# A change to a kernel

A Trainium2 kernel in raw Bass. Each change is traced through the code before it is run; then its result is given, and at the end why.

## The inputs

From the reference program:

~~~python
D_MODEL = 1024
BATCH = 1
SEQ = 256
DEPTH = 1
FOX_HEADS = 8
FOX_HEAD_DIM = 64
FOX_WIDTH = FOX_HEADS * FOX_HEAD_DIM
RET_HEADS = 4
RET_HEAD_DIM = 128
RET_WIDTH = RET_HEADS * RET_HEAD_DIM
MIX_WIDTH = FOX_WIDTH + RET_WIDTH
D_FF = 4 * D_MODEL
Q_BLOCK = 128
RET_CHUNK = 128
ROPE_BASE = 10000.0
EPS = 1e-6
N_MOD = 6
IN_COLS = 4 * FOX_WIDTH + FOX_HEADS + 4 * RET_WIDTH
DEPTH_2 = 2
NSA_HEADS = 8
NSA_KV_GROUPS = 2
NSA_HPG = NSA_HEADS // NSA_KV_GROUPS
NSA_HEAD_DIM = 64
NSA_WIDTH = NSA_HEADS * NSA_HEAD_DIM
NSA_KV_WIDTH = NSA_KV_GROUPS * NSA_HEAD_DIM
NSA_N_KV = 6
CMP_BLOCK = 32
CMP_STRIDE = 16
SEL_BLOCK = 64
SEL_TOP_N = 16
WINDOW = 512
NSA_QBLOCK = 64
POOL_WINDOWS = (2, 4, 8, 16)
POOL_GROUPS = len(POOL_WINDOWS)
POOL_WIDTH = D_MODEL - NSA_WIDTH
POOL_GROUP_DIM = POOL_WIDTH // POOL_GROUPS
A_IN = NSA_WIDTH + NSA_N_KV * NSA_KV_WIDTH + 3 * NSA_HEADS + POOL_WIDTH
GLA_HEADS = 4
GLA_KEY_WIDTH = D_MODEL // 2
GLA_VAL_WIDTH = D_MODEL
GLA_GATE_RANK = 16
def setup_inputs(seed=0):
    out = dict(first_inputs(seed))
    for name, value in second_inputs(seed + 1).items():
        if name != "x":
            out[name + "_2"] = value
    return out
def setup_inputs(seed=0):
    import zlib
    import numpy as np
    out = dict(_drawn_inputs(seed))
    spreads = {}
    factors = {'q_norm_gain': 8.0,
     'k_norm_gain': 8.0,
     'fox_out_gain': 8.0,
     'ret_out_gain': 7.239,
     'a_cmp_pos_2': 7.672,
     'a_cmp_b1_2': 54.69,
     'c_gate_b_2': 5.543}
    for name, (base, spread) in spreads.items():
        noise = np.random.default_rng([zlib.crc32(name.encode()), seed]).standard_normal(out[name].shape)
        drawn = base * np.exp(spread * noise) if base else spread * noise
        out[name] = __import__('jax').numpy.asarray(drawn.astype(out[name].dtype))
    for name, factor in factors.items():
        out[name] = (out[name] * factor).astype(out[name].dtype)
    return out
~~~

## The kernel

This version passes the check below. Parts that the changes do not touch are left out, as marked.

~~~python
from contextlib import ExitStack
import concourse.bass as bass
from concourse import mybir
F32 = mybir.dt.float32
F32R = mybir.dt.float32r
BF16 = mybir.dt.bfloat16
ACT = mybir.ActivationFunctionType
ALU = mybir.AluOpType
AX = mybir.AxisListType.X
P = 128
D = 1024
S = 256
NT = S // P
KC = D // P
# ... lines 15 to 20 left out
RAW = 6
SPL = 6
LEAD = 3
BLK = 4
KPT = 2
# ... lines 26 to 30 left out
W_IN = [0, 512, 1024, 1536, 2056, 2568, 3080, 3592]
# ... lines 32 to 35 left out
T_IN = 0
T_OUT = T_IN + BLK * len(W_IN)
T_MLP0 = T_OUT + 2 * BLK
T_AIN = T_MLP0 + MLP_TILES
T_AOUT = T_AIN + BLK * len(A_IN)
T_MLP1 = T_AOUT + 2 * BLK
T_CIN = T_MLP1 + MLP_TILES
# ... lines 43 to 57 stand in the diff
    return seq
RAW_SEQ = raw_plan()
W_AT = [r for r, (kind, n) in enumerate(RAW_SEQ) if kind == "w"]
ADA_AT = [r for r, (kind, n) in enumerate(RAW_SEQ) if kind == "ada"]
def raw_of(s):
# ... lines 63 to 70 stand in the diff
C_SBUF = C_MIX + 512
C_TRC, C_SUF, C_IND, C_CAU = C_MIX, C_MIX + 128, C_MIX + 256, C_MIX + 258
C_GLA = 386
# ... lines 74 to 76 left out
def constants():
# ... lines 78 to 83 left out
    c[:, C_TRI:C_TRI + P] = s <= t
    c[:, C_TRI + P:C_TRI + 2 * P] = 1.0
# ... lines 86 to 118 left out
def block_program(nc, dram, out):
    with ExitStack() as ctx:
        def sb(name, shape, dt=F32):
            return ctx.enter_context(nc.sbuf_tensor(name, shape, dt))
        def sem(name):
            return ctx.enter_context(nc.semaphore(name))
# ... lines 125 to 128 left out
        hT_hi = sb("hT_hi", [P, KC, S], F32R)
        hT_lo = sb("hT_lo", [P, KC, S], F32R)
        acc = sb("acc", [P, 6 * D])
        rows = sb("rows", [P, 2, D])
        proj = sb("proj", [P, NT, 3072])
        qT = sb("qT", [P, 2 * D])
# ... lines 135 to 140 left out
        cst = sb("cst", [P, C_SBUF])
# ... lines 142 to 147 left out
        cvec = sb("cvec", [P, 4, KC])
# ... lines 149 to 155 left out
        rstd = sb("rstd", [P, 80])
# ... lines 157 to 166 left out
        PJ = ctx.enter_context(nc.psum_tensor("PJ", [P, 4, 512], F32))
        AT = ctx.enter_context(nc.psum_tensor("AT", [P, 4, 512], F32))
# ... lines 169 to 171 left out
        raw_done = sem("raw_done")
        w_used = sem("w_used")
# ... lines 174 to 177 left out
        acc_zero, ld_bada, ld_bada2 = sem("acc_zero"), sem("ld_bada"), sem("ld_bada2")
        exp_c = sem("exp_c")
        cast_done = sem("cast_done")
        mod_mm, mod_row = sem("mod_mm"), sem("mod_row")
# ... lines 182 to 184 left out
        src_ready = sem("src_ready")
        tr_done, hThi_done, hTlo_done = sem("tr_done"), sem("hThi_done"), sem("hTlo_done")
# ... lines 187 to 212 left out
        def bank(pb, t):
            return PJ[:, 2 * (pb % 2) + t, :]
        B_IN, B_OUT = 0, 8
# ... lines 216 to 227 left out
        S_N1, S_FQ, S_FK, S_FO, S_RO, S_N2, S_LN, S_GO = 0, 2, 18, 34, 50, 58, 62, 70
# ... lines 229 to 232 left out
        NSA_O = (3, 0)
        PV_DONE = [(2, 6), (14, 18)]
        def rows_of(t):
# ... lines 236 to 242 stand in the diff
                return AT[:, 2 * j + t, :]
            return AT[:, 2 * t + j, :]
        u4 = lambda a: a[:, :, :].rearrange("p a (b s) -> p (a b) s", b=2)
        def split_dst(n, j):
            if n in (1, 7) and j == 0:
                return u4(uhi), u4(ulo)
            return hT_hi[:, 4 * j:4 * j + 4, :], hT_lo[:, 4 * j:4 * j + 4, :]
# ... lines 250 to 253 left out
        raw_slot = lambda r: raw[:, r % RAW, :]
        block = ctx.enter_context(nc.Block())
        @block.sync
        def _(sp):
            def fetch(r, src, view=None):
                if r >= RAW:
                    sp.wait_ge(raw_done, r - RAW + 1)
                dst = raw_slot(r)
                sp.dma_start(dst if view is None else view(dst), src).then_inc(raw_full[r % RAW], 16)
            def fetch_w(s, src, view=None):
                fetch(raw_of(s), src, view)
                r = raw_of(s) + 1
                while r < len(RAW_SEQ) and RAW_SEQ[r][0] == "ada":
                    fetch_ada(r)
# ... lines 268 to 276 stand in the diff
            def fetch_block(w, s0, col, n=512):
                for i in range(BLK):
                    fetch_w(s0 + i, *proj_tile(w, i * KPT * P, col, n))
            def fetch_out(w, s0, row0):
                q = 0
                for half in range(2):
                    for h in range(2):
                        for i in range(2):
                            fetch_w(s0 + q, *proj_tile(w, (row0 + 512 * half) % D + i * KPT * P, 512 * h))
                            q += 1
            w1_view = lambda d: d.rearrange("p (k n) -> p k n", k=4)
            def fetch_mlp(w1, w2, s0):
                at = lambda v, n: bass.ds(v, n) if not isinstance(v, int) else slice(v, v + n)
                def up(j, half):
                    src = w1[half * 512:(half + 1) * 512, at(j * FFB, FFB)]
# ... lines 292 to 296 left out
                for k, f in enumerate([up(0, 0), up(0, 1), up(1, 0), up(1, 1), down(0, 0), down(0, 1), up(2, 0), up(2, 1)]):
                    fetch_w(s0 + k, *f)
                with sp.Fori(0, TURNS) as i:
                    for q in range(TURN):
                        for k, (src, view) in enumerate(steps(i * TURN + q)):
                            r = raw_of(s0 + 8 + 4 * q + k)
                            sp.wait_ge(raw_done, i * (4 * TURN) + (r - RAW + 1))
                            dst = raw_slot(r)
                            sp.dma_start(dst if view is None else view(dst), src).then_inc(raw_full[r % RAW], 16)
# ... lines 306 to 314 stand in the diff
            for b, (col, n) in enumerate(A_IN):
                fetch_block(dram["a_w_in_2"][0], T_AIN + BLK * b, col, n)
            fetch_out(dram["a_w_out_2"][0], T_AOUT, 512)
            fetch_mlp(dram["mlp_w1_2"][0], dram["mlp_w2_2"][0], T_MLP1)
            for b, col in enumerate(C_IN):
                fetch_block(dram["c_w_in_2"][0], T_CIN + BLK * b, col)
            fetch_out(dram["c_w_out_2"][0], T_COUT, 0)
            fetch_mlp(dram["mlp_w1_2"][1], dram["mlp_w2_2"][1], T_MLP2)
            for t in range(NT):
                for j in range(2):
                    sp.wait_ge(src_ready, units(9) + 2 * t + j + 1)
# ... lines 326 to 329 left out
        def _(pool):
# ... lines 331 to 338 left out
            nc.gpsimd.memset(acc[:, 0:2 * D], 0.0).then_inc(acc_zero, 1)
            pool.wait_ge(acc_zero, 1)
            pool.dma_start(acc[0:1, 0:2 * D], dram["b_ada"][:, 0:2 * D]).then_inc(ld_bada, 16)
            nc.gpsimd.memset(acc[:, 2 * D:], 0.0).then_inc(acc_zero, 1)
            pool.wait_ge(acc_zero, 2)
            pool.dma_start(acc[0:1, 2 * D:], dram["b_ada"][:, 2 * D:]).then_inc(ld_bada2, 16)
# ... lines 345 to 350 left out
            pool.wait_ge(tr_done, units(1))
            pool.wait_ge(acc_zero, 4)
            nc.gpsimd.memset(qT[64:P, :], 0.0).then_inc(acc_zero, 1)
            pool.wait_ge(acc_zero, 5)
            pool.dma_start(qT[64:72, :], dram["sel_c"]).then_inc(ld_sel, 16)
# ... lines 356 to 363 left out
            pool.wait_ge(src_ready, units(2))
            pool.dma_start(tab[:, :], dram["bands_c"]).then_inc(ld_tab, 16)
            def load_ln(n):
                g, b = (("ln1_g_2", "ln1_b_2"), ("ln2_g_2", "ln2_b_2"))[n % 2]
                bcast(rows[:, 0, :], dram[g][n // 2]).then_inc(ld_row, 16)
                bcast(rows[:, 1, :], dram[b][n // 2]).then_inc(ld_row, 16)
# ... lines 370 to 372 left out
            pool.wait_ge(src_ready, units(4))
# ... lines 374 to 381 left out
            bcast(acc[:, GB:GB + 512], dram["c_gate_b_2"][0]).then_inc(ld_gla, 16)
            bcast(acc[:, NG:NG + 256], dram["c_norm_g_2"][0]).then_inc(ld_gla, 16)
            pool.dma_start(acc[0:16, GW2:GW2 + 512], dram["c_gate_w2_2"][0]).then_inc(ld_gla, 16)
            pool.dma_start(cst[:, C_MIX:C_MIX + C_GLA], dram["const_c"][:, C_SBUF:]).then_inc(ld_gla, 16)
# ... lines 386 to 389 left out
            pool.wait_ge(src_ready, units(6))
# ... lines 391 to 393 left out
            pool.wait_ge(src_ready, units(7))
# ... lines 395 to 399 left out
            pool.wait_ge(src_ready, units(9))
# ... lines 401 to 404 left out
        def _(act):
            order = [0]
            def link(ins):
                order[0] += 1
                ins.then_inc(aseq, 1)
                act.wait_ge(aseq, order[0])
            nxt = [0]
            def hi_to(s1):
                while nxt[0] <= s1:
                    s = nxt[0]
                    r = raw_of(s)
                    act.wait_ge(raw_full[r % RAW], 16 * (r // RAW + 1))
                    if s >= SPL:
                        act.wait_ge(w_used, s - SPL + 1)
                    nc.scalar.activation(whi[:, s % SPL, :], raw_slot(r), ACT.Copy).then_inc(hi_done, 1)
                    nxt[0] += 1
# ... lines 421 to 425 left out
            def quarter_hi(n, q):
                t, j = QUARTERS[n][q]
                act.wait_ge(tr_done, units(n) + q + 1)
                if n in T_LAST and in_hT(n, j):
                    act.wait_ge(w_used, T_LAST[n])
                nc.scalar.activation(split_dst(n, j)[0][:, :, rows_of(t)],
                                     tr_bank(n, t, j).rearrange("p (c s) -> p c s", c=4),
                                     ACT.Copy).then_inc(hThi_done, 1)
            def mod_row_out(n):
                for j in range(2):
                    act.wait_ge(mod_mm, 2 * n + 2)
# ... lines 437 to 451 left out
            def mlp(m, s0):
                j0 = m * MLP_STEPS
                def hi(k, i):
                    s, r = s0 + k, raw_of(s0 + k)
                    act.wait_ge(raw_full[r % RAW], i * (4 * TURN // RAW * 16) + 16 * (r // RAW + 1))
                    act.wait_ge(w_used, i * (4 * TURN) + (s - SPL + 1))
                    nc.scalar.activation(whi[:, s % SPL, :], raw_slot(r), ACT.Copy).then_inc(hi_done, 1)
                def relu(j, i=None):
# ... lines 460 to 462 left out
                    act.wait_ge(w_used, at(used, 4 * TURN))
# ... lines 464 to 470 left out
                for t in range(NT):
# ... lines 472 to 475 left out
                    else:
                        act.wait_ge(w_used, s0 + 2)
# ... lines 478 to 491 left out
                hi_to(s0 + MLP_TILES - 1)
                relu(MLP_STEPS - 1)
            act.dma_start(cvec[:, 0, :], dram["c"].rearrange("a (k p) -> p (a k)", p=P),
# ... lines 495 to 497 left out
            act.dma_start(cst[:, 0:C_MIX], dram["const_c"][:, 0:C_MIX]).then_inc(ld_cst, 16)
            act.wait_ge(ld_c, 16)
            nc.scalar.activation(cvec[:, 1, :], cvec[:, 0, :], ACT.Exp, scale=-1.0).then_inc(exp_c, 1)
            act.wait_ge(ld_x, 16 * NT)
            for t in range(NT):
                nc.scalar.activation(kT[:, t * D:(t + 1) * D], x[:, t, :], ACT.Square,
                                     accum_out=stat[:, S_N1 + t:S_N1 + t + 1]).then_inc(sq_done, 1)
# ... lines 505 to 511 stand in the diff
            act.dma_start(qkgain[:, 0:1], dram["q_norm_gain"].rearrange("a d -> d a"),
# ... lines 513 to 522 stand in the diff
            act.dma_start(cst[:, C_MIX:], dram["const_c"][:, C_MIX:C_SBUF]).then_inc(ld_cst, 16)
            act.dma_start(fgain, dram["fox_out_gain"].rearrange("a h d -> a (h d)").broadcast_to(
                [P, 512])).then_inc(ld_sm, 16)
# ... lines 526 to 535 left out
                          allow_slow_non_contiguous=True).then_inc(ld_sm, 16)
            def ff_logs():
                act.wait_ge(ff_abs, 1)
# ... lines 539 to 545 stand in the diff
                    nc.scalar.activation(sc[:, t, :], bank(b, t), ACT.Square).then_inc(sq_done, 1)
            def minus_cum():
                act.wait_ge(cum_mm, 1)
# ... lines 549 to 552 left out
            def heads_out(f):
                t, j = (f // 2) % 2, f % 2
                act.wait_ge(hd_tr, f + 1)
                if f == 0:
                    act.wait_ge(cast_done, 3)
                dst = (qT if f < 4 else kT)[0:64, :].rearrange("d (h s) -> d h s", h=8)
                gain = qkgain[:, 2:3] if f < 4 else qkgain[:, 1:2]
                nc.scalar.activation(dst[:, 4 * j:4 * j + 4, rows_of(t)],
                                     AT[0:64, 2 + f % 2, :].rearrange("d (h s) -> d h s", h=4), ACT.Copy,
                                     scale=gain).then_inc(hd_done, 1)
            def block_out(pb, s_end, col, n=512, scale=1.0):
                act.wait_ge(w_used, s_end)
# ... lines 565 to 582 left out
            def turned_out(f):
                t = f % 2
                act.wait_ge(src_ready, units(1) + 2)
                act.wait_ge(rt_tr, f + 1)
                nc.scalar.activation(rows[:, f // 2, :].rearrange("d (h s) -> d h s", h=4)[:, :, rows_of(t)],
# ... lines 588 to 591 left out
                act.wait_ge(sc_free, 6 + t)
                nc.scalar.activation(sc[:, 0, :], AT[:, 2 + t, :], ACT.Square).then_inc(sq_done, 1)
            def gates_ln(b, col):
# ... lines 595 to 603 stand in the diff
                15: [lambda: exps(4), lambda: gates_ln(3, OG)], 16: [lambda: exps(5)],
                17: [lambda: gate_sig(0, proj[:, 0, OG:OG + 512]), lambda: gate_sig(1, proj[:, 1, OG:OG + 512])],
                18: [lambda: fox_squares(1)],
                21: [lambda: turned_out(0), lambda: turned_out(1)],
                22: [lambda: quarter_hi(1, 0), lambda: quarter_hi(1, 1), lambda: mod_row_out(2)],
                25: [lambda: turned_out(2), lambda: turned_out(3)],
                27: [lambda: block_out(6, T_IN + 28, RV)],
# ... lines 611 to 614 left out
            tiles(T_OUT, T_OUT + 4, {
                0: [lambda: gate_sig(2, proj[:, 0, RG:RG + 512]), lambda: gate_sig(3, proj[:, 1, RG:RG + 512])],
                1: [lambda: mod_row_out(4)], 2: [lambda: quarter_hi(1, 2), lambda: quarter_hi(1, 3)],
# ... lines 618 to 667 left out
            def u_out():
                act.wait_ge(w_used, T_AIN + 16)
                for t in range(NT):
                    nc.scalar.activation(proj[:, t, N_U:N_U + 512], bank(B_AIN + 3, t), ACT.Copy).then_inc(bank_free[1], 1)
# ... lines 672 to 681 left out
            def nsa_hi(t):
                act.wait_ge(at_pv, PV_DONE[1][t])
                act.wait_ge(cv_mm, 1)
                act.wait_ge(w_used, T_AOUT)
# ... lines 686 to 750 left out
            def r_ln(j):
                act.wait_ge(w_used, T_CIN + 20 + 4 * j)
# ... lines 753 to 767 left out
            tiles(T_COUT, T_COUT + 4, {
                0: [lambda: r_sig(1)], 2: [lambda: quarter_hi(7, 2), lambda: quarter_hi(7, 3)],
            })
            hi_to(T_MLP2 + 1)
            for q in range(4):
                quarter_hi(8, q)
                hi_to(T_MLP2 + 3) if q == 1 else None
            mlp(2, T_MLP2)
        @block.vector
        def _(dve):
            order = [0]
            def link(ins):
                order[0] += 1
# ... lines 781 to 792 stand in the diff
                    if kind == "w":
                        dve.wait_ge(hi_done, n + 1)
                        tt(wlo[:, n % SPL, :], raw_slot(r), whi[:, n % SPL, :].bitcast(F32),
                           ALU.subtract).then_inc(raw_done, 1)
                    else:
# ... lines 798 to 805 stand in the diff
                    lo_to(s + LEAD)
                    for step in after.get(s - s0, ()):
                        step()
            def quarter_lo(n, q):
                t, j = QUARTERS[n][q]
                dve.wait_ge(hThi_done, units(n) + q + 1)
                hi, lo = split_dst(n, j)
                tt(lo[:, :, rows_of(t)], tr_bank(n, t, j).rearrange("p (c s) -> p c s", c=4),
                   hi[:, :, rows_of(t)].bitcast(F32), ALU.subtract).then_inc(hTlo_done, 1)
            asked = [0]
            def rstd_wait():
                asked[0] += 1
                dve.wait_ge(rstd_ready, asked[0])
            def variance(col, n, width, eps=EPS):
                ts(stat[:, col:col + n], stat[:, col:col + n], 1.0 / width, eps, ALU.mult, ALU.add).then_inc(var_ready, 1)
            mod = lambda i: acc[:, i * D:(i + 1) * D]
            half = lambda j: slice(512 * j, 512 * (j + 1))
            def product_wait(pb, t, h, s_end):
                if t == 0:
                    dve.wait_ge(prod_done, 2 * PROD[pb] + h + 1)
                else:
                    dve.wait_ge(w_used, s_end[h])
# ... lines 828 to 835 left out
            def ln_half(n, pb, t, h, s_end):
                product_wait(pb, t, h, s_end)
                xs = x[:, t, half(h)]
                stt(xs, xs, ALPHA, bank(pb + h, t), ALU.mult, ALU.add).then_inc(bank_free[(pb + h) % 2], 1)
                dve.wait_ge(bank_free[(pb + h) % 2], 2 * ((pb + h) // 2) + t + 1)
                link(nc.vector.bn_stats(bn[:, t, 6 * h:6 * h + 6], xs))
            def ln_end(n, t, between=None):
                c = S_LN + 2 * n + t
                link(nc.vector.bn_aggr(bn[:, t, 12:14], bn[:, t, 0:12].rearrange("p (a b) -> p a b", a=2)))
                ts(stat[:, c:c + 1], bn[:, t, 13:14], LN_EPS, None, ALU.add).then_inc(var_ready, 1)
                dve.wait_ge(ld_row, 32 * (n + 1))
                for j in range(2):
                    xs = x[:, t, half(j)]
                    link(stt(xs, xs, bn[:, t, 12:13], rows[:, 0, half(j)], ALU.subtract, ALU.mult))
                    rstd_wait() if j == 0 else None
                    stt(xs, xs, rstd[:, c:c + 1], rows[:, 1, half(j)], ALU.mult, ALU.add).then_inc(src_ready, 1)
# ... lines 852 to 862 left out
            def gate_min(k, z, e):
                dve.wait_ge(gt_ln, k + 1)
                return stt(e, z, 0.0, e, ALU.min, ALU.subtract).then_inc(gt_min, 1)
            def mlp(m, s0):
                j0 = m * MLP_STEPS
                def lo(k, i):
                    s, r = s0 + k, raw_of(s0 + k)
                    dve.wait_ge(hi_done, i * (4 * TURN) + (s + 1))
                    tt(wlo[:, s % SPL, :], raw_slot(r), whi[:, s % SPL, :].bitcast(F32), ALU.subtract)\
                        .then_inc(raw_done, 1)
# ... lines 873 to 888 left out
                lo_to(s0 + 7)
# ... lines 890 to 895 left out
                nxt[0] = raw_of(s0 + MLP_TILES - 8)
                lo_to(s0 + MLP_TILES - 5)
                square(MLP_STEPS - 2)
                lo_to(s0 + MLP_TILES - 1)
                square(MLP_STEPS - 1)
            dve.wait_ge(exp_c, 1)
            link(ts(cvec[:, 1, :], cvec[:, 1, :], 1.0, None, ALU.add))
# ... lines 903 to 932 stand in the diff
            def ff_start():
                dve.wait_ge(ff_mm, 1)
                lf2 = lambda k: lf[:, k, :].rearrange("p (t h) -> p t h", t=NT)
                link(tt(lf2(0), AT[:, 0, 0:16].rearrange("p (t h) -> p t h", t=NT),
                        bfor[:, :].unsqueeze(1).broadcast_to([P, NT, 8]), ALU.add))
                stt(lf[:, 1, :], lf[:, 0, :], -1.0, lf[:, 0, :], ALU.mult, ALU.max).then_inc(ff_abs, 1)
            def ff_end():
                dve.wait_ge(ff_ln, 1)
                stt(lf[:, 4, :], lf[:, 0, :], 0.0, lf[:, 3, :], ALU.min, ALU.subtract).then_inc(ff_done, 1)
            def head_norm(b, col, sq0):
                for t in range(NT):
                    c = col + 8 * t
                    dve.wait_ge(sq_done, sq0 + t + 1)
                    ins = nc.vector.tensor_reduce(stat[:, c:c + 8], heads8(sc[:, t, :]), AX, ALU.add)
                    ins.then_inc(sc_free, 1)
                    dve.wait_ge(sc_free, 2 * b + t + 1)
                    variance(c, 8, 64)
                for t in range(NT):
                    c = col + 8 * t
                    rstd_wait()
                    tt(heads8(proj[:, t, FQ + 512 * b:FQ + 512 * (b + 1)]), heads8(bank(b, t)),
                       wide(rstd[:, c:c + 8], 64), ALU.mult).then_inc(qk_norm, 1)
                    dve.wait_ge(qk_norm, 2 * b + t + 1)
                    dve.nop().then_inc(bank_free[b % 2], 1)
            def cum_rows():
# ... lines 958 to 986 left out
            def fox_final(t):
                rstd_wait()
# ... lines 989 to 993 left out
                tt(o, o, proj[:, t, OG:OG + 512], ALU.mult).then_inc(src_ready, 1)
# ... lines 995 to 999 left out
            def rotate(b, dst, k):
                dve.wait_ge(w_used, T_IN + BLK * (b + 1))
# ... lines 1002 to 1021 left out
            def ret_norm():
# ... lines 1023 to 1025 left out
                for t in range(NT):
                    rstd_wait()
                    link(tt(proj[:, t, FK:FK + 512].rearrange("p (h d) -> p h d", h=4),
                            AT[:, 2 + t, :].rearrange("p (h d) -> p h d", h=4),
                            wide(rstd[:, S_RO + 4 * t:S_RO + 4 * t + 4], P), ALU.mult))
                    link(tt(proj[:, t, FK:FK + 512], proj[:, t, FK:FK + 512], rgain, ALU.mult))
            def ret_gates():
                for t in range(NT):
                    o = proj[:, t, FK:FK + 512]
                    gate_min(2 + t, bank(7, t), proj[:, t, RG:RG + 512])
                    tt(o, o, bank(7, t), ALU.mult).then_inc(bank_free[1], 1)
            def ret_final():
                for t in range(NT):
                    o = proj[:, t, FK:FK + 512]
                    dve.wait_ge(bank_free[1], 2 * 3 + t + 1)
# ... lines 1041 to 1048 stand in the diff
                     lambda: squares_summed(7, S_FO, 8, 64, 5)],
                15: [lambda: probs_out(3), lambda: maxima(4), out_gates],
                16: [lambda: probs_out(4), lambda: maxima(5), lambda: fox_final(0)],
# ... lines 1052 to 1061 left out
            lo_to(T_MLP0 + 1)
# ... lines 1063 to 1069 left out
            def norm2_end(t, between=None):
# ... lines 1071 to 1075 left out
                rstd_wait()
                dve.wait_ge(mod_row, 6)
                for j in range(2):
                    h = qT[:, t * D + 512 * j:t * D + 512 * (j + 1)]
                    stt(h, h, rstd[:, c:c + 1], mod(3)[:, half(j)], ALU.mult, ALU.add).then_inc(src_ready, 1)
# ... lines 1081 to 1092 left out
            for t in range(NT):
                for h in range(2):
                    add_gated(B_MLP0, t, h, (T_AIN, T_AIN), mod(5)).then_inc(src_ready, 1)
# ... lines 1096 to 1123 left out
            def compressed_out():
                dve.wait_ge(c2_mm, 1)
                nc.vector.tensor_copy(gel[:, 0, 0:30], AT[0:64, 0, 64:94]).then_inc(c2_done, 1)
                tt(proj[0:HC, 0, VCB:VCB + 512].rearrange("r (h d) -> r h d", h=8),
                   AT[0:HC, 0, 96:160].unsqueeze(1).broadcast_to([HC, 8, 64]),
                   cst[0:HC, C_HM:C_HM + 8].unsqueeze(2).broadcast_to([HC, 8, 64]), ALU.mult).then_inc(c2_done, 1)
# ... lines 1130 to 1165 left out
            def nsa_lo(t):
                dve.wait_ge(on_hi, t + 1)
                tt(hT_lo[:, 0:4, rows_of(t)], AT[:, NSA_O[t], :].rearrange("p (c s) -> p c s", c=4),
                   hT_hi[:, 0:4, rows_of(t)].bitcast(F32), ALU.subtract).then_inc(on_lo, 1)
# ... lines 1170 to 1212 left out
            def gla_abs():
                for t in range(NT):
                    dve.wait_ge(z_mm, t + 1)
                    link(tt(la(t), AT[:, 2 + t, :], acc[:, GB:GB + 512], ALU.add))
                    stt(prT[:, t, :], la(t), -1.0, la(t), ALU.mult, ALU.max).then_inc(z_abs, 1)
            def gla_log():
                for t in range(NT):
                    dve.wait_ge(z_ln, t + 1)
                    stt(la(t), la(t), 0.0, prT[:, t, :], ALU.min, ALU.subtract).then_inc(loga_done, 1)
# ... lines 1222 to 1229 left out
            def gla_causal():
                for t in range(NT):
                    dve.wait_ge(ga_mm, t + 1)
                    tt(prT[:, t, :].rearrange("p (h s) -> p h s", h=4),
                       AT[:, 2 + t, :].rearrange("p (h s) -> p h s", h=4),
                       cst[:, C_CAU:C_CAU + P].unsqueeze(1).broadcast_to([P, 4, P]), ALU.mult).then_inc(ga_done, 1)
# ... lines 1236 to 1249 left out
            def gla_norm(t):
# ... lines 1251 to 1257 left out
                rstd_wait()
# ... lines 1259 to 1266 left out
            def r_logit(j):
                for t in range(NT):
                    o = proj[:, t, half(j)]
                    tt(o, o, bank(B_CIN + 4 + j, t), ALU.mult).then_inc(bank_free[j], 1)
            def r_final(j):
                for t in range(NT):
# ... lines 1273 to 1275 left out
                    tt(o, o, r_at(j, t), ALU.mult).then_inc(src_ready, 1)
# ... lines 1277 to 1294 left out
        def _(pe):
            mm = nc.tensor.matmul
            def transposes(n, q, src, waits=()):
                t, j = QUARTERS[n][q]
                pe.wait_ge(src_ready, units(n) + q + 1)
                for s, v in waits:
                    pe.wait_ge(s, v)
                for c in range(4):
                    ins = nc.tensor.transpose(tr_bank(n, t, j)[:, c * P:(c + 1) * P], src(t, 4 * j + c), ident)
                ins.then_inc(tr_done, 1)
            from_x = lambda t, c: x[:, t, c * P:(c + 1) * P]
            from_q = lambda t, c: qT[:, t * D + c * P:t * D + (c + 1) * P]
# ... lines 1307 to 1311 left out
            def tile_part(o, s, t, hi, lo, k0, n=512, start=False, stop=False):
                for kk in range(KPT):
                    w = slice(512 * kk, 512 * kk + n)
                    ins = three(o[:, 0:n], hi[:, k0 + kk, rows_of(t)], lo[:, k0 + kk, rows_of(t)], whi[:, s % SPL, w],
                                wlo[:, s % SPL, w], start and kk == 0, stop and kk == KPT - 1)
                return ins
# ... lines 1318 to 1320 left out
            def tile_of(pb, s0, i, n=512):
                s = s0 + i
                pe.wait_ge(raw_done, raw_of(s) + 1)
                for t in range(NT):
                    if i == 0:
                        bank_wait(pb, t)
                    ins = tile_part(bank(pb, t), s, t, hT_hi, hT_lo, KPT * i, n, i == 0, i == BLK - 1)
                ins.then_inc(w_used, 1)
            def first_block(pb, s0, stage, turn1):
                for t in range(NT):
# ... lines 1331 to 1333 left out
                    for i in range(BLK):
                        if i % 2 == 0:
                            pe.wait_ge(hTlo_done, units(stage) + 2 * t + i // 2 + 1)
                        if t == 0:
                            pe.wait_ge(raw_done, raw_of(s0 + i) + 1)
                        ins = tile_part(bank(pb, t), s0 + i, t, hT_hi, hT_lo, KPT * i, 512, i == 0, i == BLK - 1)
                        if t == NT - 1:
                            ins.then_inc(w_used, 1)
            def out_first(pb, s0, q):
                h, i = q // 2, q % 2
                pe.wait_ge(raw_done, raw_of(s0 + q) + 1)
# ... lines 1345 to 1348 left out
                ins.then_inc(w_used, 1)
            def out_second(pb, s0, k0, done, ready, early):
                for t in range(NT):
                    pe.wait_ge(done, ready + t + 1)
                    for q in range(4):
# ... lines 1354 to 1357 left out
                        if t == 0:
                            pe.wait_ge(raw_done, raw_of(s) + 1)
                        ins = tile_part(bank(pb + h, t), s, t, hT_hi, hT_lo, k0 + KPT * i, stop=i == 1)
                        if t == NT - 1:
                            ins.then_inc(w_used, 1)
# ... lines 1363 to 1370 left out
            def mod_bcast(n, bank0):
                pe.wait_ge(raw_done, ADA_AT[KC * n + KC - 1] + 1)
                i = ADA_ORDER[n]
                for j in range(2):
                    ins = mm(AT[:, bank0 + j, :], cst[:, C_TRI + P:C_TRI + 2 * P],
                             acc[:, i * D + 512 * j:i * D + 512 * (j + 1)], start=True, stop=True)
                    ins.then_inc(mod_mm, 1)
            def mlp(m, s0, pb, stage, src, early=None, spare=None):
                j0 = m * MLP_STEPS
                def up_first(t, half):
                    pe.wait_ge(hTlo_done, units(stage) + 2 * t + half + 1)
                    s = s0 + half
                    if t == 0:
                        pe.wait_ge(raw_done, raw_of(s) + 1)
# ... lines 1385 to 1389 left out
                    if t == NT - 1:
                        ins.then_inc(w_used, 1)
# ... lines 1392 to 1401 left out
                def up(j, k0, i=None, middle=None):
# ... lines 1403 to 1405 left out
                    for half in range(2):
                        s = s0 + k0 + half
                        pe.wait_ge(raw_done, at(raw_of(s) + 1, 4 * TURN))
# ... lines 1409 to 1421 left out
                        ins.then_inc(w_used, 1)
# ... lines 1423 to 1427 left out
                def down(j, k0, i=None, first=False):
                    at = lambda v, d: v if i is None else i * d + v
                    pe.wait_ge(ulo_done, at(j0 + j + 1, TURN))
                    for f in range(2):
                        s = s0 + k0 + f
                        pe.wait_ge(raw_done, at(raw_of(s) + 1, 4 * TURN))
# ... lines 1434 to 1438 left out
                        ins.then_inc(w_used, 1)
# ... lines 1440 to 1457 left out
                for t in range(NT):
                    for j, k0 in ((14, 60), (15, 62)):
                        for f in range(2):
                            s = s0 + k0 + f
                            last = j == MLP_STEPS - 1 and f == 1
                            if t == 0:
                                if f == 0:
                                    pe.wait_ge(ulo_done, j0 + j + 1)
                                pe.wait_ge(raw_done, raw_of(s) + 1)
# ... lines 1467 to 1472 left out
                            if t == NT - 1:
                                ins.then_inc(w_used, 1)
            def softmax_scores(n):
# ... lines 1476 to 1481 left out
                for u, h in enumerate(heads):
                    rows = slice(0, 104) if fox else slice(0, 64)
# ... lines 1484 to 1498 left out
            def mixer(pb, s0, stage, turn1, cols, between):
                first_block(pb, s0, stage, turn1)
                for b, n in enumerate(cols):
                    for i in range(BLK):
                        if b:
                            tile_of(pb + b, s0 + BLK * b, i, n)
                        if b or i == BLK - 1:
                            for step in between.get(BLK * b + i, ()):
                                step()
            def quarters(n, src, qs, waits=()):
                def run():
# ... lines 1510 to 1520 stand in the diff
            def cumulate():
                pe.wait_ge(ff_done, 1)
                for p0, c0 in ((64, 0), (96, S)):
                    mm(AT[p0:p0 + 8, 1, c0:c0 + S], lf[:, 4, 0:8], cst[:, C_TRI:C_TRI + S], start=True, stop=False)
                    ins = mm(AT[p0:p0 + 8, 1, c0 + P:c0 + S], lf[:, 4, 8:16], cst[:, C_TRI:C_TRI + P],
                             start=False, stop=True)
                ins.then_inc(cum_mm, 1)
            def head_transposes(f):
                t, j = (f // 2) % 2, f % 2
                pe.wait_ge(qk_norm, 2 * (f // 4) + t + 1)
                if f >= 2:
                    pe.wait_ge(hd_done, f - 1)
                c0 = FQ if f < 4 else FK
                for a in range(4):
                    h = 4 * j + a
                    ins = nc.tensor.transpose(AT[0:64, 2 + f % 2, a * P:(a + 1) * P],
                                              proj[:, t, c0 + 64 * h:c0 + 64 * (h + 1)], ident)
                ins.then_inc(hd_tr, 1)
# ... lines 1539 to 1576 left out
            def ret_scores(h):
# ... lines 1578 to 1582 left out
                mm(AT[:, h % 2, S:S + P], k[:, P:S], q[:, P:S], start=True, stop=True).then_inc(rs_mm, 1)
            def ret_values(h):
                pe.wait_ge(rp_done, h + 1)
                if h == 0:
                    pe.wait_ge(bank_free[0], 8)
                    pe.wait_ge(hTlo_done, units(1) + 2)
                v = lambda t: proj[:, t, RV + h * P:RV + (h + 1) * P]
                o = slice(h * P, (h + 1) * P)
                mm(AT[:, 2, o], pr[:, h % 2, 0:P], v(0), start=True, stop=True)
                mm(AT[:, 3, o], pr[:, h % 2, P:S], v(0), start=True, stop=False)
                mm(AT[:, 3, o], pr[:, h % 2, S:S + P], v(1), start=False, stop=True).then_inc(rv_mm, 1)
            def scale_row():
                pe.wait_ge(rp_done, 4)
                mod_bcast(3, 0)
            def shift_row():
                pe.wait_ge(mod_row, 4)
# ... lines 1599 to 1606 stand in the diff
                15: [lambda: V_(2), lambda: T_(3), lambda: S_(4)], 16: [lambda: V_(3), lambda: T_(4), lambda: S_(5)],
                17: [lambda: V_(4), lambda: T_(5)], 18: [lambda: V_(5)],
                21: [lambda: turn(0), lambda: turn(1)], 22: [fox_quarters, gate_row],
                25: [lambda: turn(2), lambda: turn(3)],
                26: [lambda: ret_scores(0), lambda: ret_scores(1)],
                27: [lambda: ret_values(0), lambda: ret_scores(2), lambda: ret_values(1), lambda: ret_scores(3)],
# ... lines 1613 to 1619 stand in the diff
                out_first(B_OUT, T_OUT, q)
                if q == 1:
                    shift_row()
# ... lines 1623 to 1625 left out
            out_second(B_OUT, T_OUT, 4, hTlo_done, units(1) + 2, quarters(2, from_q, (0,), [(mod_row, 6)]))
            def gate_f_row():
                mod_bcast(5, 2)
            mlp(0, T_MLP0, B_MLP0, 2, from_q, quarters(3, from_x, (0, 1)), gate_f_row)
# ... lines 1630 to 1733 left out
            S_, T_, V_ = nsa_scores, nsa_probs, nsa_values
            between = {
# ... lines 1736 to 1747 left out
            between = {0: [lambda: V_(11), lambda: T_(12), lambda: S_(14)],
# ... lines 1749 to 1778 left out
            def cumulated():
                for t in range(NT):
# ... lines 1781 to 1783 left out
                    mm(AT[:, 2 * t + 1, :], cst[:, C_SUF:C_SUF + P], la, start=True, stop=True).then_inc(b_mm, 1)
# ... lines 1785 to 1837 left out
            between = {
# ... lines 1839 to 1846 left out
            for q in range(4):
                if q == 0:
                    pe.wait_ge(hTlo_done, units(7) + 2)
# ... lines 1850 to 1865 left out
    arrays, dram = {}, {}
# ... lines 1867 to 1869 left out
        dram[name] = nc.dram_tensor(f"in_{name}_dram", a.shape, _mybir.dt.from_np(a.dtype), kind="ExternalInput").ap()
# ... lines 1871 to 1874 left out
~~~

## The check

Each version is built for the chip and then run in the instruction-level simulator with its race detector on. The run must end, and the outputs must be finite and agree with the reference within bounds. A version can fail by a data race, a semaphore race, a deadlock, NaN or inf, wrong values, a read of memory that it has not written, or a refusal by the build. The simulator fills memory that was never written with NaN and refuses most reads of bytes that still belong to an earlier tile.

## Change 1, to the kernel above

~~~diff
--- before.py
+++ after.py
@@ -43,15 +43,16 @@
 T_COUT = T_CIN + BLK * len(C_IN)
 T_MLP2 = T_COUT + 2 * BLK
 T_END = T_MLP2 + MLP_TILES
+FIRST = [(0, 0), (0, 1), (1, 0), (1, 1), (0, 2), (0, 3), (1, 2), (1, 3)]
 ADA_ORDER = [1, 0, 2, 4, 3, 5]
 ADA_FIRST = 2 * KC
 def raw_plan():
-    seq = [("ada", n) for n in range(ADA_FIRST)]
+    seq = [("ada", n) for n in range(KC)] + [("w", s) for s in range(4)] + [("ada", n) for n in range(KC, ADA_FIRST)]
     n = ADA_FIRST
-    for s in range(T_END):
+    for s in range(4, T_END):
         seq.append(("w", s))
         k = s - T_MLP0
-        if (4 <= s < 36 and s % 4 != 3) or k in (2, 3, 4, 5, 56, 57, 58, 59):
+        if (8 <= s < 36 and s % 7 != 0) or k in (2, 3, 4, 5, 56, 57, 58, 59):
             seq.append(("ada", n))
             n += 1
     assert n == 6 * KC
@@ -63,8 +64,8 @@
     return W_AT[s]
 def units(n):
     return 4 * n - (4 if n > 4 else 0)
-QUARTERS = {n: [(0, 0), (0, 1), (1, 0), (1, 1)] for n in (0, 2, 3, 5, 6, 8)}
-QUARTERS[1] = QUARTERS[7] = [(0, 0), (1, 0), (0, 1), (1, 1)]
+QUARTERS = {n: [(0, 0), (0, 1), (1, 0), (1, 1)] for n in (2, 3, 5, 6, 8)}
+QUARTERS[0] = QUARTERS[1] = QUARTERS[7] = [(0, 0), (1, 0), (0, 1), (1, 1)]
 C_ID, C_TRI, C_NEG, C_M01, C_MNG, C_HM = 0, 128, 384, 512, 542, 572
 C_MIX = 580
 C_COS, C_SIN = C_MIX, C_MIX + 256
@@ -236,7 +237,7 @@
             return slice(t * P, (t + 1) * P)
         def tr_bank(n, t, j):
             if n == 0:
-                return (PJ[:, 2, :], PJ[:, 3, :], AT[:, 0, :], AT[:, 1, :])[2 * t + j]
+                return AT[:, 1 + 2 * t, :]
             if n == 1:
                 return AT[:, 2 + t, :]
             if n == 7:
@@ -268,9 +269,13 @@
                     r += 1
             def fetch_ada(r):
                 n = RAW_SEQ[r][1]
-                col = ADA_ORDER[n // KC] * D
-                k = n % KC
-                fetch(r, dram["w_ada"][0, k * P:(k + 1) * P, col:col + D])
+                rows = slice(n % KC * P, (n % KC + 1) * P)
+                if n < ADA_FIRST:
+                    fetch(r, dram["w_ada"][0, rows, 0:2 * D].rearrange("p (a b c) -> p a b c", a=2, b=2)[:, :, n // KC, :],
+                          lambda d: d.rearrange("p (a c) -> p a c", a=2))
+                else:
+                    col = ADA_ORDER[n // KC] * D
+                    fetch(r, dram["w_ada"][0, rows, col:col + D])
             def proj_tile(w, row, col, n=512):
                 src = w[row:row + KPT * P, col:col + n].rearrange("(k p) n -> p k n", p=P)
                 return src, lambda d: d.rearrange("p (k n) -> p k n", k=KPT)[:, :, 0:n]
@@ -306,9 +311,11 @@
                 for k, f in enumerate([down(13, 0), down(13, 1), up(15, 0), up(15, 1),
                                        down(14, 0), down(14, 1), down(15, 0), down(15, 1)]):
                     fetch_w(s0 + MLP_TILES - 8 + k, *f)
-            for r in range(ADA_FIRST):
+            for r in range(KC):
                 fetch_ada(r)
-            for b, col in enumerate(W_IN):
+            for q, (b, i) in enumerate(FIRST):
+                fetch_w(T_IN + q, *proj_tile(dram["w_in"][0], i * KPT * P, W_IN[b]))
+            for b, col in list(enumerate(W_IN))[2:]:
                 fetch_block(dram["w_in"][0], T_IN + BLK * b, col)
             fetch_out(dram["w_out"][0], T_OUT, 0)
             fetch_mlp(dram["w_mlp_in"][0], dram["w_mlp_out"][0], T_MLP0)
@@ -505,7 +512,11 @@
             act.wait_ge(ld_cst, 16)
             nc.scalar.activation(identb[:, :], ident, ACT.Copy).then_inc(cast_done, 1)
             nc.scalar.activation(negb[:, :], cst[:, C_NEG:C_NEG + P], ACT.Copy).then_inc(cast_done, 1)
-            act.wait_ge(raw_done, ADA_FIRST - 4)
+            hi_to(0)
+            quarter_hi(0, 0)
+            hi_to(1)
+            quarter_hi(0, 1)
+            hi_to(3)
             act.dma_start(wsm[:, :, 0:8], dram["w_in"][0][:, FF_COL:FF_COL + 8].rearrange(
                 "(k p) n -> p k n", p=P)).then_inc(ld_sm, 16)
             act.dma_start(bfor[:, :], dram["b_forget"].broadcast_to([P, 8])).then_inc(ld_sm, 16)
@@ -513,10 +524,10 @@
                           allow_slow_non_contiguous=True).then_inc(ld_sm, 16)
             act.dma_start(qkgain[:, 1:2], dram["k_norm_gain"].rearrange("a d -> d a"),
                           allow_slow_non_contiguous=True).then_inc(ld_sm, 16)
-            hi_to(1)
-            for q in range(4):
-                quarter_hi(0, q)
-                hi_to(3) if q == 1 else None
+            hi_to(4)
+            quarter_hi(0, 2)
+            hi_to(5)
+            quarter_hi(0, 3)
             act.wait_ge(ld_sm, 64)
             nc.scalar.activation(qkgain[:, 2:3], qkgain[:, 0:1], ACT.Copy, scale=0.125).then_inc(cast_done, 1)
             nc.scalar.activation(wsm_hi[:, :, 0:8], wsm[:, :, 0:8], ACT.Copy).then_inc(wsm_hi_done, 1)
@@ -539,7 +550,7 @@
                 link(nc.scalar.activation(lf[:, 2, :], lf[:, 1, :], ACT.Exp, scale=-1.0))
                 nc.scalar.activation(lf[:, 3, :], lf[:, 2, :], ACT.Ln, bias=1.0).then_inc(ff_ln, 1)
             def head_squares(b):
-                act.wait_ge(w_used, T_IN + BLK * (b + 1))
+                act.wait_ge(w_used, T_IN + (6, 8)[b])
                 for t in range(NT):
                     if b > 0:
                         act.wait_ge(sc_free, 2 * (b - 1) + t + 1)
@@ -595,9 +606,8 @@
                 act.wait_ge(w_used, T_IN + BLK * (b + 1))
                 gate_ln([bank(b, t) for t in range(NT)], [proj[:, t, col:col + 512] for t in range(NT)])
             tiles(T_IN, T_OUT, {
-                3: [ff_logs, lambda: head_squares(0)], 5: [minus_cum],
-                6: [lambda f=f: heads_out(f) for f in range(4)],
-                7: [lambda: head_squares(1)],
+                5: [ff_logs, lambda: head_squares(0)], 7: [lambda: head_squares(1), minus_cum],
+                8: [lambda f=f: heads_out(f) for f in range(4)],
                 10: [lambda f=f: heads_out(f) for f in range(4, 8)],
                 11: [lambda: block_out(2, T_IN + 12, FV), lambda: exps(0)],
                 12: [lambda: exps(1)], 13: [lambda: exps(2)], 14: [lambda: exps(3), lambda: fox_squares(0)],
@@ -781,12 +791,12 @@
                 ins.then_inc(dseq, 1)
                 dve.wait_ge(dseq, order[0])
             tt, ts, stt = nc.vector.tensor_tensor, nc.vector.tensor_scalar, nc.vector.scalar_tensor_tensor
-            ada_at = lambda n: acc[:, ADA_ORDER[n // KC] * D:(ADA_ORDER[n // KC] + 1) * D]
             heads8 = lambda a: a.rearrange("p (h d) -> p h d", h=8)
             wide = lambda a, d: a.unsqueeze(2).broadcast_to([P, a.shape[1], d])
             nxt = [0]
             def lo_to(s1):
-                end = W_AT[s1 + 1] if s1 + 1 < T_END else len(RAW_SEQ)
+                raw_to(W_AT[s1 + 1] if s1 + 1 < T_END else len(RAW_SEQ))
+            def raw_to(end):
                 while nxt[0] < end:
                     r = nxt[0]
                     kind, n = RAW_SEQ[r]
@@ -798,8 +808,12 @@
                         dve.wait_ge(raw_full[r % RAW], 16 * (r // RAW + 1))
                         if r >= 1:
                             dve.wait_ge(raw_done, r)
-                        stt(ada_at(n), raw_slot(r), cvec[:, 3, n % KC:n % KC + 1], ada_at(n), ALU.mult, ALU.add)\
-                            .then_inc(raw_done, 1)
+                        if n < ADA_FIRST:
+                            sums = acc[:, 0:2 * D].rearrange("p (a b c) -> p a b c", a=2, b=2)[:, :, n // KC, :]
+                            tile = raw_slot(r).rearrange("p (a c) -> p a c", a=2)
+                        else:
+                            sums, tile = acc[:, ADA_ORDER[n // KC] * D:(ADA_ORDER[n // KC] + 1) * D], raw_slot(r)
+                        stt(sums, tile, cvec[:, 3, n % KC:n % KC + 1], sums, ALU.mult, ALU.add).then_inc(raw_done, 1)
                     nxt[0] += 1
             def tiles(s0, s1, after):
                 for s in range(s0, s1):
@@ -903,30 +917,36 @@
             link(nc.vector.reciprocal(cvec[:, 2, :], cvec[:, 1, :]))
             link(tt(cvec[:, 3, :], cvec[:, 2, :], cvec[:, 0, :], ALU.mult))
             dve.wait_ge(ld_bada, 16)
-            lo_to(-1)
-            dve.wait_ge(ld_bada2, 16)
+            raw_to(KC)
             for t in range(NT):
                 dve.wait_ge(sq_done, t + 1)
                 variance(S_N1 + t, 1, D)
-            dve.wait_ge(mod_mm, 2)
-            for t in range(NT):
-                for j in range(2):
-                    ins = stt(qT[:, t * D + 512 * j:t * D + 512 * (j + 1)], AT[:, j, :], 1.0, x[:, t, half(j)],
-                              ALU.add, ALU.mult)
-            link(ins)
-            dve.wait_ge(mod_mm, 4)
-            def shifted(t):
-                rstd_wait()
-                for j in range(2):
-                    h = qT[:, t * D + 512 * j:t * D + 512 * (j + 1)]
-                    stt(h, h, rstd[:, S_N1 + t:S_N1 + t + 1], AT[:, 2 + j, :], ALU.mult, ALU.add).then_inc(src_ready, 1)
-            shifted(0)
-            shifted(1)
+            def scaled(t, j):
+                dve.wait_ge(mod_mm, 2 * j + 1)
+                return stt(qT[:, t * D + 512 * j:t * D + 512 * (j + 1)], AT[:, 0, :], 1.0, x[:, t, half(j)],
+                           ALU.add, ALU.mult)
+            def shifted(t, j):
+                dve.wait_ge(mod_mm, 2 * j + 2)
+                rstd_wait() if j == 0 else None
+                h = qT[:, t * D + 512 * j:t * D + 512 * (j + 1)]
+                stt(h, h, rstd[:, S_N1 + t:S_N1 + t + 1], AT[:, 2, :], ALU.mult, ALU.add).then_inc(src_ready, 1)
+            link(scaled(0, 0))
+            shifted(0, 0)
             lo_to(0)
             quarter_lo(0, 0)
+            link(scaled(1, 0))
+            shifted(1, 0)
+            lo_to(1)
             quarter_lo(0, 1)
             lo_to(3)
+            link(scaled(0, 1))
+            shifted(0, 1)
+            dve.wait_ge(ld_bada2, 16)
+            lo_to(4)
             quarter_lo(0, 2)
+            link(scaled(1, 1))
+            shifted(1, 1)
+            lo_to(5)
             quarter_lo(0, 3)
             dve.wait_ge(wsm_hi_done, 1)
             tt(wsm_lo[:, :, 0:8], wsm[:, :, 0:8], wsm_hi[:, :, 0:8].bitcast(F32), ALU.subtract).then_inc(wsm_done, 1)
@@ -1041,8 +1061,8 @@
                     dve.wait_ge(gt_sig, 2 + t + 1)
                     tt(o, o, proj[:, t, RG:RG + 512], ALU.mult).then_inc(src_ready, 1)
             tiles(T_IN, T_OUT, {
-                3: [ff_start, ff_end, lambda: head_norm(0, S_FQ, 2)], 5: [cum_rows],
-                7: [lambda: head_norm(1, S_FK, 4)],
+                5: [ff_start, ff_end, lambda: head_norm(0, S_FQ, 2)],
+                7: [lambda: head_norm(1, S_FK, 4), cum_rows],
                 11: [lambda: maxima(0)], 12: [lambda: probs_out(0), lambda: maxima(1)],
                 13: [lambda: probs_out(1), lambda: maxima(2)],
                 14: [lambda: fox_out(0), lambda: probs_out(2), lambda: maxima(3),
@@ -1510,11 +1530,41 @@
                     for q in qs:
                         transposes(n, q, src, waits)
                 return run
+            def mod_half(j):
+                pe.wait_ge(raw_done, ADA_AT[KC * j + KC - 1] + 1)
+                for i in range(2):
+                    c = ADA_ORDER[i] * D + 512 * j
+                    mm(AT[:, 2 * i, :], cst[:, C_TRI + P:C_TRI + 2 * P], acc[:, c:c + 512], start=True, stop=True)\
+                        .then_inc(mod_mm, 1)
+            def first_half(t):
+                pe.wait_ge(hTlo_done, units(0) + t + 1)
+                for q in range(4):
+                    b, i = FIRST[q]
+                    if t == 0:
+                        pe.wait_ge(raw_done, raw_of(T_IN + q) + 1)
+                    ins = tile_part(bank(B_IN + b, t), T_IN + q, t, hT_hi, hT_lo, KPT * i, start=i == 0)
+                    if t == NT - 1:
+                        ins.then_inc(w_used, 1)
+            def second_half(b, t):
+                pe.wait_ge(hTlo_done, units(0) + NT + t + 1)
+                for q in (4 + 2 * b, 5 + 2 * b):
+                    i = FIRST[q][1]
+                    if t == 0:
+                        pe.wait_ge(raw_done, raw_of(T_IN + q) + 1)
+                    ins = tile_part(bank(B_IN + b, t), T_IN + q, t, hT_hi, hT_lo, KPT * i, stop=i == BLK - 1)
+                    if t == NT - 1:
+                        ins.then_inc(w_used, 1)
             pe.wait_ge(ld_cst, 16)
-            mod_bcast(0, 0)
-            mod_bcast(1, 2)
+            mod_half(0)
             transposes(0, 0, from_q)
+            first_half(0)
             transposes(0, 1, from_q)
+            first_half(1)
+            mod_half(1)
+            transposes(0, 2, from_q)
+            second_half(0, 0)
+            transposes(0, 3, from_q)
+            second_half(0, 1)
             def forget_logits():
                 pe.wait_ge(wsm_done, 1)
                 small(8, AT, ff_mm)
@@ -1599,8 +1649,7 @@
                 mod_bcast(4, 0)
             S_, T_, V_ = fox_scores, prob_transposes, fox_values
             between = {
-                3: [forget_logits], 5: [cumulate],
-                6: [lambda f=f: head_transposes(f) for f in range(4)],
+                8: [lambda f=f: head_transposes(f) for f in range(4)],
                 10: [lambda f=f: head_transposes(f) for f in range(4, 8)],
                 11: [lambda: S_(0)], 12: [lambda: T_(0), lambda: S_(1)],
                 13: [lambda: V_(0), lambda: T_(1), lambda: S_(2)], 14: [lambda: V_(1), lambda: T_(2), lambda: S_(3)],
@@ -1613,7 +1662,15 @@
                 28: [lambda: ret_values(2), lambda: ret_values(3)],
                 30: [scale_row],
             }
-            mixer(B_IN, T_IN, 0, quarters(0, from_q, (2, 3), [(src_ready, 4)]), [512] * len(W_IN), between)
+            forget_logits()
+            for t in range(NT):
+                second_half(1, t)
+            cumulate()
+            for b in range(2, len(W_IN)):
+                for i in range(BLK):
+                    tile_of(B_IN + b, T_IN + BLK * b, i)
+                    for step in between.get(BLK * b + i, ()):
+                        step()
             for q in range(4):
                 if q == 0:
                     pe.wait_ge(hTlo_done, units(1) + 2)
~~~

### Trace

1. The hunks, in order.
   - FIRST is new; `raw_plan` becomes 8 ada, w0–3, 8 ada, then the rest, with ada slots from s=8.
   - QUARTERS[0] becomes (0,0),(1,0),(0,1),(1,1), and `tr_bank(0)` becomes AT bank 1 or 3.
   - `fetch_ada` takes a column half of both scale and shift for n<16; the sync fetches follow FIRST.
   - ACT drops its wait on `raw_done` 12 and interleaves `hi_to` with `quarter_hi(0, q)`. `head_squares` waits `w_used` 6 or 8, and the step tables move.
   - DVE gets `raw_to`, strided ada sums in acc, `scaled`/`shifted` per quarter, and moved table steps.
   - PE gets `mod_half`, `first_half`, `second_half`, a new prologue, and no `mixer` call for B_IN.

2. Does the plan still count to 48? The opening gives n=0..15. For s in 8..35, multiples of 7 (14, 21, 28, 35) drop out, leaving 24. The eight k values give 8, so 16+24+8=48 and the assert holds. The old plan also had 24 before s=36, so MLP raw positions, their slots mod 6 and the loop thresholds do not move.

3. Raw indices: ada 0..7 at r=0..7, w0..w3 at r=8..11, ada 8..15 at r=12..19, w4 at r=20. On sync, `for r in range(KC)` issues 0..7. `fetch_w(0)` issues r=8 and finds r=9 is "w". `fetch_w(3)` issues 11, then its while loop issues 12..19. The fetches match RAW_SEQ.

4. Ada layout: the source `0:2 * D` is split a=2, b=2, c=512 and index `n // KC` picks half b. The slot view (a c) holds 2×512=1024. The acc view uses the same split. `mod_half(j)` reads `ADA_ORDER[i] * D + 512 * j`, so i=0 puts scale in AT 0 and i=1 puts shift in AT 2. `scaled` reads AT 0 and `shifted` reads AT 2. Values agree.

5. ld_bada2: ada 16 is the first to touch acc beyond 2D and comes after w8. `dve.wait_ge(ld_bada2, 16)` stands before `lo_to(4)`, so it is covered.

6. AT reuse: does `mod_half(1)` overwrite AT 0/2 while DVE reads? `transposes(0, 1)` waits `src_ready` 2, set by `shifted(1, 0)`, whose `scaled(1, 0)` was linked before it. Does `transposes(0, 2)` overwrite AT 1 under its readers? `first_half(1)` waits `hTlo_done` 2, which follows `quarter_lo` 0 and 1, and each of those waited for its ACT read. Both reuses are ordered.

7. Does the interleaved prologue make progress? PE by program order:
   - `mod_half(0)` waits `raw_done` ADA_AT[7]+1=8. DVE's `raw_to(KC)` gives 8, and mod_mm reaches 2.
   - `transposes(0, 0, from_q)` waits `src_ready` 1. DVE's `scaled(0, 0)` and `shifted(0, 0)` give it, and tr_done becomes 1.
   - `first_half(0)` waits `hTlo_done` 1.

   ACT: `hi_to(0)` makes hi_done 1. `quarter_hi(0, 0)` waits tr_done 1 and gives hThi_done 1. `hi_to(1)` makes hi_done 2.
   DVE: `lo_to(0)` is `raw_to(W_AT[1])`=`raw_to(9)`, so raw_done is 9. `quarter_lo(0, 0)` gives hTlo_done 1, so PE enters the q loop.

8. Inside `first_half(0)` t is 0, so each q runs `pe.wait_ge(raw_done, raw_of(T_IN + q) + 1)`:
   - q=0 needs 9, which is present.
   - q=1 needs 10.
   - q=2 needs 11.
   - q=3 needs 12.

   DVE meanwhile: `scaled(1, 0)` waits mod_mm 1 and `shifted(1, 0)` waits mod_mm 2, both present, so src_ready is 2. `lo_to(1)` is `raw_to(W_AT[2])`=`raw_to(10)`, which handles r=9, so raw_done is 10. PE passes q=1 and waits for 11 at q=2.

9. Who supplies 11? Only DVE's w path for r=10, reached by `lo_to(3)`. Before it stands `quarter_lo(0, 1)`, whose first instruction is `dve.wait_ge(hThi_done, units(n) + q + 1)`=2. ACT supplies that in `quarter_hi(0, 1)`, after `act.wait_ge(tr_done, units(n) + q + 1)`=2. tr_done 2 comes from `transposes(0, 1, from_q)`, which PE issues only after all of `first_half(0)`.

   The cycle is PE waiting raw_done ≥ 11, DVE waiting hThi_done ≥ 2, ACT waiting tr_done ≥ 2, and PE again.

10. Could something outside break it? Could `lo_to(1)` run further than r=9? Its bound is W_AT[2]; w0, w1, w2 are at 8, 9, 10, and no ada lies between, so it stops at 10. Could ACT's `hi_to(3)` help? It follows `quarter_hi(0, 1)`, and in any case hi_done does not raise raw_done. The printed raw_done increments are all on DVE. The rstd wait in `shifted(1, 0)` depends on the ACT norm work before `hi_to(0)` or on omitted lines; if it blocked, that too would leave PE short of 11. The Trainium skill's overview says each engine has its own instruction stream and synchronises only by semaphores, so a blocked PE stream does not jump ahead to the transposes.

11. Remaining places, briefly. mod_mm still totals 4 before `mod_bcast(2)`. Ada 23 falls after w16 (used at step 22), ada 31 after w25 (step 30), and ada 39 after w34, inside DVE's lead of 3. `head_squares` waits 6 and 8: `second_half(0, 1)` brings w_used to 6 and `second_half(1, 1)` to 8. These counts agree.

12. Weighing: data layout, bank reuse and counts hold, and no race appears in the new prologue. The three-engine cycle of step 9 depends on program order and fixed thresholds alone, so it is met on every schedule, before the first input projection finishes. The forecast is a run that stops with PE at `raw_done` 11.

Verdict before the run: it deadlocks (chance of passing: 3 in 100).

### Result

The version deadlocked.

~~~text
DeadlockException: Deadlock detected!
simulate(): machine quiescent with 46 timeline(s) still parked — deadlock:
  core 0 I-1197: parked on SemWait { wait: SyncWait { sync_type: semaphore, id: 131, ant_name: Some("tr_done"), wait_mode: sem_ge_imm, wait_value: Some(4), wait_reg: None }, receive_overhead_ns: 8 }
  core 0 I-1288: parked on SemWait { wait: SyncWait { sync_type: semaphore, id: 131, ant_name: Some("tr_done"), wait_mode: sem_ge_imm, wait_value: Some(2), wait_reg: None }, receive_overhead_ns: 8 }
  core 0 I-2834: parked on SemWait { wait: SyncWait { sync_type: semaphore, id: 132, ant_name: Some("hThi_done"), wait_mode: sem_ge_imm, wait_value: Some(2), wait_reg: None }, receive_overhead_ns: 7 }
  core 0 I-4628: parked on SemWait { wait: SyncWait { sync_type: semaphore, id: 107, ant_name: Some("raw_done"), wait_mode: sem_ge_imm, wait_value: Some(11), wait_reg: None }, receive_overhead_ns: 29 }
[cut]
~~~

## Trying a fix

Step 9 of the trace found this fault. In the message I-4628 is the wait for `raw_done` 11 in `first_half(0)`, I-2834 the one for `hThi_done` 2 in `quarter_lo(0, 1)`, and I-1288 the one for `tr_done` 2 in `quarter_hi(0, 1)`. The rest is cut.

~~~diff
--- before.py
+++ after.py
@@ -1558,6 +1558,6 @@
             mod_half(0)
             transposes(0, 0, from_q)
+            transposes(0, 1, from_q)
             first_half(0)
-            transposes(0, 1, from_q)
             first_half(1)
             mod_half(1)
~~~

`transposes(0, 1)` needs only `src_ready` 2, which DVE reaches without `first_half(0)`, and it writes AT 3 while quarter 0 uses AT 1. `tr_done` 2 then frees ACT and DVE, and `lo_to(3)` brings `raw_done` to 20, enough for both first halves and `mod_half(1)`. `second_half(0, 0)` needs 22, which `lo_to(5)` supplies before `quarter_lo(0, 3)`. The remaining risk is a hidden race in left-out waits around the moved `cum_rows` or the earlier small loads. Chance of passing: 82 in 100.

The patched version passed the check.

The run bears out that issuing `transposes(0, 1, from_q)` before `first_half(0)` breaks the cycle; the named risk around `cum_rows` and the small loads did not show. The patched version was not run on a chip. The patch cures the fault. It gives up one overlap: the first two trips of `first_half(0)`, which need `raw_done` 9 and 10, no longer run ahead of that transpose. Only the first could have run before `src_ready` was 2, since DVE brings `raw_done` to 10 in `lo_to(1)`, after `shifted(1, 0)`.

## Why change 1 failed

The deciding rule comes from the code: a stream stops at its unmet wait, and nothing behind that wait is issued. The Trainium skill's overview gives each engine its own stream, tied to the others only by semaphores. Its hang guide names unsatisfiable waits as a cause of hangs, so a chip would hang too (not run).

Before the change, the prologue issued `transposes(0, 0, from_q)` and `transposes(0, 1, from_q)` back to back, ahead of `mixer` and its projection tiles. DVE could therefore pass `quarter_lo(0, 1)` and reach `lo_to(3)` whatever the tiles waited for.

The `tr_done` 4 wait (I-1197) is likely Pool's `units(1)` wait, a bystander.

The trace in hindsight. No step needs correcting for this result. Steps 7 to 9 decided it. Recounted, w0, w1 and w2 sit at 8, 9 and 10, and the ada total is 16+24+8=48.

Step 10 left a doubt about the rstd wait, whose ACT side is partly in omitted lines. The result settles it: DVE is parked in `quarter_lo(0, 1)`, which lies past `shifted(1, 0)`. Step 11's claims about later counts lie past the stop; the patched version keeps those lines and passes. The trace named no second fault, and the runs showed none.

To carry over. When a prologue is cut into interleaved pieces across engines, list each engine's waits in program order and check that every threshold, those inside a loop up to its last trip included, can be reached without a step the waiting engine issues only after that wait.
